# A change to a kernel

A Trainium2 kernel in raw Bass. Each change is traced through the code before it is run; then its result is given, and at the end why.

## The inputs

From the reference program:

~~~python
D_MODEL = 1024
BATCH = 1
SEQ = 512
DEPTH = 1
HEAD_DIM = 64
A_Q_HEADS = 8
A_KV_HEADS = 2
A_GROUP = A_Q_HEADS // A_KV_HEADS
B_GROUPS = ((128, 1), (512, 4), (2048, 16))
B_HEADS_PER_GROUP = 4
B_HEADS = B_HEADS_PER_GROUP * len(B_GROUPS)
GRID_W = 64
ROPE_THETA = 10000.0
Q_BLOCK = 128
N_EXPERTS = 16
EXPERT_FF = 1024
EC_CAPACITY_FACTOR = 2
NORM_EPS = 1e-6
NEG_INF = -1e30
A_Q_W = A_Q_HEADS * HEAD_DIM
A_KV_W = A_KV_HEADS * HEAD_DIM
B_W = B_HEADS * HEAD_DIM
B_OUT_W = B_HEADS_PER_GROUP * HEAD_DIM
N_IN = A_Q_W + 2 * A_KV_W + 3 * B_W + 2 * D_MODEL
kernel_name = "hybrid_gqa2drope_dilated_alibi_ecmoe"
_drawn_inputs = setup_inputs
def setup_inputs(seed: int = 0) -> dict:
    key = jax.random.key(seed)
    ks = jax.random.split(key, 16)
    f32 = jnp.float32
    nrm = lambda k, shape, fan_in: jax.random.normal(k, shape, f32) * (fan_in ** -0.5)
    gain = lambda k, shape: 1.0 + 0.02 * jax.random.normal(k, shape, f32)
    return {
        "x": jax.random.normal(ks[0], (BATCH, SEQ, D_MODEL), f32),
        "norm1_g": gain(ks[1], (DEPTH, D_MODEL)),
        "w_in": nrm(ks[2], (DEPTH, D_MODEL, N_IN), D_MODEL),
        "b_gates": 0.1 * jax.random.normal(ks[3], (DEPTH, 2 * D_MODEL), f32),
        "q_norm_g": gain(ks[4], (DEPTH, HEAD_DIM)),
        "k_norm_g": gain(ks[5], (DEPTH, HEAD_DIM)),
        "w_o_a": nrm(ks[6], (DEPTH, A_Q_W, D_MODEL), A_Q_W),
        "w_o_b": nrm(ks[7], (DEPTH, B_OUT_W, D_MODEL), B_OUT_W),
        "w_out": nrm(ks[8], (DEPTH, D_MODEL, D_MODEL), D_MODEL),
        "norm2_g": gain(ks[9], (DEPTH, D_MODEL)),
        "w_router": nrm(ks[10], (DEPTH, D_MODEL, N_EXPERTS), D_MODEL),
        "w_gate": nrm(ks[11], (DEPTH, N_EXPERTS, D_MODEL, EXPERT_FF), D_MODEL),
        "w_up": nrm(ks[12], (DEPTH, N_EXPERTS, D_MODEL, EXPERT_FF), D_MODEL),
        "w_down": nrm(ks[13], (DEPTH, N_EXPERTS, EXPERT_FF, D_MODEL), EXPERT_FF),
        "normf_g": gain(ks[14], (D_MODEL,)),
    }
def setup_inputs(seed=0):
    import zlib
    import numpy as np
    out = dict(_drawn_inputs(seed))
    spreads = {}
    factors = {'norm1_g': 7.175,
     'b_gates': 7.675,
     'q_norm_g': 8.0,
     'k_norm_g': 8.0,
     'norm2_g': 3.278,
     'normf_g': 2.876}
    for name, (base, spread) in spreads.items():
        noise = np.random.default_rng([zlib.crc32(name.encode()), seed]).standard_normal(out[name].shape)
        drawn = base * np.exp(spread * noise) if base else spread * noise
        out[name] = __import__('jax').numpy.asarray(drawn.astype(out[name].dtype))
    for name, factor in factors.items():
        out[name] = (out[name] * factor).astype(out[name].dtype)
    return out
~~~

## The kernel

This version passes the check below. Parts that the changes do not touch are left out, as marked.

~~~python
import math
from contextlib import ExitStack
import numpy as np
import concourse.bass as bass
from concourse import mybir
ALU = mybir.AluOpType
ACT = mybir.ActivationFunctionType
F32 = mybir.dt.float32
F32R = mybir.dt.float32r
AX = mybir.AxisListType.X
P = 128
SEQ = 512
D = 1024
NT = SEQ // P
KC = D // P
HD = 64
# ... lines 17 to 22 left out
NE = 16
FF = 1024
CAP = 2 * SEQ // NE
# ... lines 26 to 37 left out
RING = 4
SLOTS = 16
FIRST_PARTED, LAST_PARTED = range(8, 14), range(92, 96)
ONCE = (16, 7)
HALF_OUT = D // P // 2
SCALE = HD ** -0.5
SLOPES = [2.0 ** (-8.0 * (i + 1) / B_HEADS) for i in range(B_HEADS)]
# ... lines 45 to 52 left out
def encoder_block(nc, x, norm1_g, w_in, b_gates, q_norm_g, k_norm_g, w_o_a, w_o_b, w_out, norm2_g,
# ... lines 54 to 64 left out
    def sb(name, shape, kib, dt=F32):
        return nc.alloc_sbuf_tensor_at(name, [P] + shape, dt, offset=base + int(kib * KIB))
# ... lines 67 to 76 left out
    W0 = 111.5
# ... lines 78 to 104 left out
    x2 = sb("x2", [NT, D], 80)
# ... lines 106 to 131 left out
    HALF = KC // 2
    PART = HALF // 2
    wide_slot = [sb(f"wslot{i}", [HALF * D], kib) for i, kib in
                 enumerate((W0 + 32, 0, 16, W0 + 48, 32, 64, W0 + 64, W0 + 80))]
    wslot = [wide[:, PART * D * i:PART * D * (i + 1)].rearrange("p (k n) -> p k n", n=D)
             for wide in wide_slot for i in range(2)]
    wslot += [sb(f"wslot_once{i}", [PART, D], 48 + 8 * i) for i in range(2)]
    xn_hi = sb("xn_hi", [NT, D], W0, F32R)
    xn_lo = sb("xn_lo", [NT, D], W0 + 16, F32R)
    xn_raw = [sb(f"xn_raw{i}", [SEQ], kib) for i, kib in enumerate((107.5, 96))]
    y_hi = sb("y_hi", [D], 48, F32R)
    y_lo = sb("y_lo", [D], 52, F32R)
    give = sb("give", [2, SEQ], 56, F32R)
    actT = sb("actT", [2, NT, P], 60)
    xinT = sb("xinT", [KC, 2 * CAP], 96)
    pick = sb("pick", [NT, 2, CAP], 100, F32R)
    act = sb("act", [2, SEQ], 105.5)
# ... lines 149 to 157 stand in the diff
    junk = sb("junk", [2, SEQ], 60)
    g2 = small[:, 8:16]
    g2_rows = small[:, 192:200]
    bg = small[:, 16:32]
    ssq, rstd = small[:, 32:36], small[:, 36:40]
# ... lines 163 to 167 left out
    gq, gk = sb("gq", [HD], W0 + 70), sb("gk", [HD], W0 + 70.25)
    with ExitStack() as ctx:
# ... lines 170 to 172 left out
        bank = [psum[:, i, :] for i in range(8)]
# ... lines 174 to 228 left out
        w_slot_used = [sem(f"w_slot_used{i}") for i in range(SLOTS + len(ONCE))]
# ... lines 230 to 233 left out
        gf_done = sem("gf_done")
# ... lines 235 to 266 left out
        xin_done = sem("xin_done")
# ... lines 268 to 276 left out
        sum_hi_done = sem("sum_hi_done")
        sum_lo_done = sem("sum_lo_done")
        y_hi_done = sem("y_hi_done")
        y_lo_done = sem("y_lo_done")
        scattered = sem("scattered")
        added = sem("added")
        ssq3 = sem("ssq3")
        ssq3_summed = sem("ssq3_summed")
        rstd3 = sem("rstd3")
        gained = sem("gained")
        fin_act_done = sem("fin_act_done")
        fin_done = sem("fin_done")
# ... lines 289 to 299 left out
        NA = A_HEADS * NT
# ... lines 301 to 305 left out
        def wait_probs_free(eng, u):
            before = u - 3 if u < NA else max(u - 3, NA - 1)
            if before >= 0:
                eng.wait_ge(probs_turned, before + 1)
# ... lines 310 to 315 left out
        def tile_summed(eng, c, p=None):
            if p is None:
                p = 2 if c == NT - 1 else 1
            eng.wait_ge(proj_read_dve, N_COL + g_at[("res", p, c)] - RES0 + 1)
        HALVES = [(w, h, e) for e in range(2) for h in range(2) for w in (w_gate, w_up)]
        HALVES += [(w_down, h, e) for e in range(2) for h in range(2)]
        PAIRS = NE // 2
        def part_at(p, matrix, h, e, k):
            return 2 * (len(HALVES) * p + HALVES.index((matrix, h, e))) + k // PART
        def parted(half):
            return half < SLOTS // 2 or half in FIRST_PARTED or half in LAST_PARTED
# ... lines 327 to 332 stand in the diff
        def turn_of(m):
            return tenants[place_of(m)].index(m)
        def wait_part_used(eng, m):
            eng.wait_ge(w_slot_used[place_of(m)], turn_of(m) + 1)
        def wait_place_free(eng, m):
            if turn_of(m):
                eng.wait_ge(w_slot_used[place_of(m)], turn_of(m))
        def wait_part_in(eng, m):
            if m % 2 and not parted(m // 2):
                return
            own = [n for n in tenants[place_of(m)] if n <= m and (n % 2 == 0 or parted(n // 2))]
            eng.wait_ge(w_slot_in[place_of(m)], 16 * len(own))
# ... lines 345 to 349 left out
        def filled_at(plan, g):
            return next(i for i, steps in enumerate(plan) if steps >= KC * (g + 1))
        def q_of(hp, hh, g):
            if hp and g == 0:
                return qB_next[:, hh, :]
# ... lines 355 to 372 stand in the diff
        def xin_count(p, f):
            return 2 * p + f + 2
        def wait_split(eng, n):
            eng.wait_ge(w_split, n + 1)
# ... lines 377 to 381 left out
        def wait_used(eng, n):
            kind, i = strips[n][0:2]
            if kind in "av":
                eng.wait_ge(proj_done, g_at[("tok", kind, i // 2, NT - 1)] + 1)
            elif kind in "qk":
                eng.wait_ge(proj_done, g_at[("col",) + strips[n]] + 1)
            elif kind == "wo":
                eng.wait_ge(branch_done, 2 * (i + 1))
            else:
                eng.wait_ge(proj_done, g_at[("gate", i, int(kind == "gb"))] + 1)
        block = ctx.enter_context(nc.Block())
        @block.sync
        def _(sp):
            def load_x(c):
                sp.dma_start(x_in[:, c, :], x_t[:, c, :]).then_inc(x_tile_in[c], 16)
            def load_strip(n):
                s = strips[n]
                if n >= RING:
                    wait_split(sp, n - RING)
                raw = w_raw[:, n % RING]
                done = w_raw_in[n % RING]
                if s[0] == "wo":
                    cols = slice(P * s[1], P * (s[1] + 1))
                    sp.dma_start(raw[:, 0:OA, :], w_oa_k[:, :, cols]).then_inc(done, 16)
                    sp.dma_start(raw[:, OA:OA + OB, :], w_ob_k[:, :, cols]).then_inc(done, 16)
                    return
                if s[0] == "out":
                    sp.dma_start(raw, w_out_k[:, :, P * s[1]:P * (s[1] + 1)]).then_inc(done, 16)
# ... lines 410 to 416 left out
                sp.dma_start(raw, w_in_k[:, :, col:col + P]).then_inc(done, 16)
# ... lines 418 to 421 left out
            def load_part(m):
                n = PART * D
                place = place_of(m)
                wait_place_free(sp, m)
                sp.dma_start(wslot[place][:, :, :].rearrange("p k n -> p (k n)"),
                             rows_of(m // 2)[:, n * (m % 2):n * (m % 2) + n]).then_inc(w_slot_in[place], 16)
            def load_half(half):
                if parted(half):
                    load_part(2 * half)
                    load_part(2 * half + 1)
                    return
                wait_place_free(sp, 2 * half)
                wait_place_free(sp, 2 * half + 1)
                place = place_of(2 * half)
                sp.dma_start(wide_slot[place // 2][:, :], rows_of(half)).then_inc(w_slot_in[place], 16)
            load_x(0)
            for n in range(len(strips)):
                load_strip(n)
                if n == 1:
                    for c in range(1, NT):
# ... lines 442 to 454 stand in the diff
            load_part(8)
            wait_split(sp, len(strips) - 1)
            load_part(9)
            load_part(10)
            sp.wait_ge(proj_done, len(groups))
            for m in (7, 11, 12, 13, 14, 15, 16, 17):
                load_part(m)
            for half in range(9, len(HALVES) * PAIRS):
# ... lines 463 to 472 stand in the diff
        def _(pool):
            pool.memset(neg_half, -0.5).then_inc(neg_half_set, 1)
            pool.memset(aff_wide[:, :, NE:2 * NE], 0.0).then_inc(masks_set, 1)
            pool.wait_ge(neg_half_set, 1)
            def power(sums, into, n, width, counted, done, first):
                pool.tensor_scalar(into, sums, 1.0 / width, EPS, ALU.mult, ALU.add).then_inc(counted, 1)
                pool.wait_ge(counted, first + 1)
                pool.tensor_tensor(into, into, neg_half[:, 0:n], ALU.pow).then_inc(done, 1)
            def two_part_power(first_sum, second_sum, into, summed, n, begun, b, counted, done, first):
                pool.tensor_scalar(first_sum, first_sum, 1.0 / D, EPS, ALU.mult, ALU.add).then_inc(begun, 1)
                pool.wait_ge(begun, b)
                pool.wait_ge(summed, n)
                pool.tensor_scalar(into, second_sum, 1.0 / D, first_sum, ALU.mult, ALU.add).then_inc(counted, 1)
                pool.wait_ge(counted, first + 1)
                pool.tensor_tensor(into, into, neg_half[:, 0:1], ALU.pow).then_inc(done, 1)
            def rstd_of_x(c):
                pool.wait_ge(sumsq_done, c + 1)
                power(ssq[:, c:c + 1], rstd[:, c:c + 1], 1, D, ms_done, rstd_done, c)
# ... lines 491 to 496 left out
            for c in range(NT):
                pool.wait_ge(sumsq2, c + 1)
                if c == NT - 1:
                    pool.wait_ge(sumsq2, NT + 1)
                    pool.tensor_tensor(ssq[:, c:c + 1], ssq[:, c:c + 1], ssq_half[:, 0:1], ALU.add)\
                        .then_inc(ssq2_summed, 1)
                    pool.wait_ge(ssq2_summed, 1)
                power(ssq[:, c:c + 1], rstd[:, c:c + 1], 1, D, ms_done, rstd2, NT + c)
# ... lines 505 to 508 left out
            pool.memset(same_row[:, :, :, 1:NT], 1.0).then_inc(masks_set, 1)
            for n, (c, h) in enumerate(LOW_BY_POOL):
                pool.wait_ge(xn_copied, n + 1)
                cols = slice(SEQ * h, SEQ * h + SEQ)
                pool.tensor_tensor(xn_lo[:, c, cols], xn_raw[n % 2][:, :], xn_hi[:, c, cols].bitcast(F32),
# ... lines 514 to 520 stand in the diff
        @block.scalar
        def _(act_):
            act_.dma_start(ident[:, :], identity).then_inc(ident_in, 16)
            act_.dma_start(g1_row[0:1, :], norm1_g).then_inc(g1_in, 16)
            def square_x(c):
# ... lines 526 to 530 left out
            def high_hT(c):
                act_.wait_ge(x_turned, c + 1)
                act_.activation(hT_hi[:, :, P * c:P * c + P], turned_two[c % 2], ACT.Copy).then_inc(hT_hi_done, 1)
            def split_hi(n):
                arrived = sum(2 if t[0] == "wo" else 1 for t in strips[n % RING:n + 1:RING])
# ... lines 536 to 542 left out
                raw, hi, _ = parts_of(n)
                act_.activation(hi, raw, ACT.Copy).then_inc(w_hi_done, 1)
# ... lines 545 to 566 left out
            def read_tok(kind, p, c):
# ... lines 568 to 573 left out
                elif p < 2:
                    act_.activation(zA[:, c, 4 * p:4 * p + 4, :], src.rearrange("p (h d) -> p h d", d=HD),
                                    ACT.Copy).then_inc(proj_read_act, 1)
                else:
                    act_.activation(zA[:, c, 8:10, :], src[:, 0:P].rearrange("p (h d) -> p h d", d=HD), ACT.Copy)
                    act_.activation(vA[:, c, :], src[:, P:2 * P], ACT.Copy).then_inc(proj_read_act, 1)
# ... lines 580 to 604 left out
            def soft_exp(u, width, src):
                act_.wait_ge(nmax_done, u + 1)
                wait_probs_free(act_, u)
                act_.activation(probs_of(u)[:, 0:width], src, ACT.Exp, bias=column(nmax, u),
                                scale=1.0 if u < NA else -1.0,
# ... lines 610 to 625 left out
            def high_col(g, hh):
                _, kind, grp, hp = col_groups[g]
# ... lines 628 to 631 left out
                if kind == "q":
                    last = act_.activation(q_of(hp, hh, grp)[half, :], src[half, :], ACT.Copy,
                                           scale=SCALE / SLOPES[2 * hp + hh])
# ... lines 635 to 694 left out
            for j in range(KC):
# ... lines 696 to 710 left out
                act_.activation(mT_hi[:, j, :], m_a[:, :], ACT.Copy).then_inc(m_hi_done, 1)
            for n in range(len(strips) - RING, len(strips)):
                split_hi(n)
            def square_x2(n, c, p, cols, into):
# ... lines 715 to 717 left out
                act_.activation(squares2[:, cols], x2[:, c, cols], ACT.Square, accum_out=into).then_inc(sumsq2, 1)
# ... lines 719 to 735 left out
            def high_xn(c):
                act_.wait_ge(rstd2, c + 1)
                act_.activation(xn_hi[:, c, :].rearrange("p (h k i) -> p h k i", h=2, k=HALF),
                                x2[:, c, :].rearrange("p (h i k) -> p h k i", h=2, k=HALF), ACT.Copy,
                                scale=rstd[:, c:c + 1]).then_inc(xn_hi_done, 1)
            def read_four_parts():
                act_.wait_ge(four_parts_done, 1)
                act_.activation(four_parts[:, :, :].rearrange("p c i -> p (c i)"), bank[logit_bank[1]][:, P:3 * P],
                                ACT.Copy).then_inc(four_parts_read, 1)
            def read_two(c):
                read_four_parts()
            for step, c in ((square_tile, 0), (square_tile, 1), (read_h2, 0), (read_h2, 1), (high_xn, 0),
# ... lines 748 to 750 left out
                step(c)
            act_.wait_ge(proj_done, len(groups))
            for n, (c, h) in enumerate(LOW_BY_POOL):
# ... lines 754 to 759 left out
                act_.activation(xn_raw[n % 2][:, :].rearrange("p (k i) -> p k i", k=HALF),
                                x2[:, c, cols].rearrange("p (i k) -> p k i", k=HALF), ACT.Copy,
                                scale=rstd[:, c:c + 1]).then_inc(xn_copied, 1)
            act_.wait_ge(aff_done, NT)
# ... lines 764 to 770 stand in the diff
                    .then_inc(xin_read, 1)
            def read_xin(p, f):
                act_.wait_ge(gathered, xin_count(p, f))
                act_.wait_ge(xin_turned, xin_count(p, f) - 2)
                act_.activation(xin_of[f][:, :], bank[6 + f][:, :], ACT.Copy).then_inc(xin_read, 1)
            def sigmoid(i):
                wait_part_used(act_, part_at(i // 2, w_gate, 1, i % 2, HALF - 1))
# ... lines 778 to 780 left out
            def read_act(i):
                act_.wait_ge(act_turned, i + 1)
                act_.activation(actT[:, i % 2, :, :],
                                bank[2 * (i % 2)][:, :].rearrange("p (k i) -> p k i", i=P),
                                ACT.Copy).then_inc(actT_done, 1)
            def high_y(p, e):
                wait_part_used(act_, part_at(p, w_down, 1, e, HALF - 1))
                if p and e == 0:
                    act_.wait_ge(added, 8 * p)
                for f in range(2):
                    act_.activation(y_hi[CAP * e:CAP * e + CAP, SEQ * f:SEQ * f + SEQ],
                                    bank[4 + e][CAP * f:CAP * f + CAP, :], ACT.Copy).then_inc(y_hi_done, 1)
# ... lines 793 to 795 left out
            for p in range(PAIRS):
                if p == PAIRS - 1:
                    act_.wait_ge(give_turned, PAIRS)
                    act_.dma_start(gf[0:1, :], normf_g).then_inc(gf_in, 16)
                    act_.activation(ident_r[:, :], ident[:, :], ACT.Copy).then_inc(ident_r_done, 1)
                    high_sum(0)
                    high_sum(1)
                    act_.wait_ge(gf_spread, 1)
                    for f in range(2):
                        act_.activation(gf[:, SEQ * f:SEQ * f + SEQ], bank[2 + f][:, :], ACT.Copy).then_inc(gf_done, 1)
                sigmoid(2 * p)
# ... lines 807 to 812 stand in the diff
                if p + 1 < PAIRS:
                    read_xin(p + 1, 0)
# ... lines 815 to 821 stand in the diff
                        act_.wait_ge(ssq3, n_square - 1)
# ... lines 823 to 833 stand in the diff
                (s_hi, s_lo), (m_hi, m_lo) = stat, mov
                pe.matmul(out_, s_hi, m_hi, start=(k == 0), stop=False)
                pe.matmul(out_, s_hi, m_lo, start=False, stop=False)
                return pe.matmul(out_, s_lo, m_hi, start=False, stop=(k == n_k - 1))
            def keep_clock(n, into=tp[1]):
                for _ in range(n):
                    pe.matmul(into[:, 0:P], ident[:, :], ident[:, :], start=True, stop=True)
# ... lines 841 to 847 left out
            def pp_take(n):
                before = [m for m in range(n) if bank_of[m] == bank_of[n]]
                if before:
                    m = before[-1]
                    if by_act[m]:
                        pe.wait_ge(proj_read_act, sum(by_act[:m + 1]))
                    else:
                        pe.wait_ge(proj_read_dve, m + 1 - sum(by_act[:m + 1]))
            def res_steps(p, c, k0, k1, parts_done=None):
# ... lines 857 to 863 left out
                for k in range(k0, k1):
                    if parts_done is not None:
                        pe.wait_ge(parts_done, k + 1)
                    mm = split_product(bank[bank_of[n]][:, 0:width * P], k, KC, [t[:, k, cols] for t in (mT_hi, mT_lo)],
                                       [w[:, some, k, :] for w in parts])
                if k1 == KC:
                    mm.then_inc(proj_done, 1)
            def tok_steps(group, n0, act_parts, k0, k1):
# ... lines 872 to 878 left out
                for k in range(k0, k1):
                    mm = split_product(bank[bank_of[n]][:, 0:2 * P], k, KC, [t[:, k, cols] for t in act_parts],
                                       [w[:, s:s + 2, k, :] for w in (w_hi, w_lo)])
                if k1 == KC:
                    mm.then_inc(proj_done, 1)
            def tok_group(group, n0, act_parts):
                tok_steps(group, n0, act_parts, 0, KC)
            def col_steps(group, n0, k0, k1):
# ... lines 887 to 890 left out
                for k in range(k0, k1):
                    mm = split_product(bank[bank_of[n]], k, KC, [w[:, n0 % RING, k, :] for w in (w_hi, w_lo)],
                                       [t[:, k, :] for t in (hT_hi, hT_lo)])
                if k1 == KC:
                    mm.then_inc(proj_done, 1)
# ... lines 896 to 913 left out
            def first_group(c):
                s = at[("a", 0)]
                n, cols = g_at[("tok", "a", 0, c)], slice(P * c, P * c + P)
                into = bank[bank_of[n]][:, 0:2 * P]
# ... lines 918 to 932 left out
                for k in range(KC):
                    mm = pe.matmul(into, hT_lo[:, k, cols], w_hi[:, s:s + 2, k, :], start=False, stop=(k == KC - 1))
# ... lines 935 to 939 left out
            for f in range(2):
                mm = pe.matmul(bank[2 + f][:, :], ones[0:1, :], g1_row[0:1, SEQ * f:SEQ * f + SEQ],
# ... lines 942 to 962 left out
            def scores_a(u):
# ... lines 964 to 966 left out
                for v in range(2):
                    mm = pe.matmul(pp[u % 3][:, :], qA[:, h, P * c:P * c + P],
                                   kA[:, h // (A_HEADS // A_KV), v, :], start=(v == 0), stop=(v == 1))
                mm.then_inc(score_done, 1)
            def scores_b(u):
# ... lines 972 to 975 left out
                for g in range(NG):
                    dst = scores_two[u % 2][:, 0:SEQ] if g == 0 else \
                        scores_two[u % 2][:, SEQ + P * (g - 1):SEQ + P * g]
                    for v in range(2):
                        keys = kB[:, head % 2, g, v, :] if g == 0 else kB[:, head % 2, g, v, cols]
                        mm = pe.matmul(dst, q_of(head // 2, head % 2, g)[:, cols], keys, start=(v == 0), stop=(v == 1))
# ... lines 982 to 995 left out
            def values_a(i):
# ... lines 997 to 1000 left out
                for k in range(NT):
                    for hh in range(2):
                        mm = pe.matmul(tp[2][HD * hh:HD * hh + HD, :], vA[:, k, HD * kv:HD * kv + HD],
                                       pT[:, hh, k, :], start=(k == 0), stop=(k == NT - 1))
                mm.then_inc(pv_done, 1)
            def values_b(hp):
# ... lines 1007 to 1013 left out
                for g in range(1, NG):
                    for c in range(NT):
                        for hh in range(2):
                            v0 = HD * (g * B_HPG + 2 * hp + hh)
                            cols = slice(P * c, P * c + P)
                            mm = pe.matmul(tp[2][HD * hh:HD * hh + HD, cols], vB[:, c, v0:v0 + HD],
                                           pT_dil[:, hh, g - 1, cols], start=False, stop=(g == NG - 1),
                                           skip_group_check=True)
# ... lines 1022 to 1074 left out
            for j in range(KC):
# ... lines 1076 to 1084 left out
                for b, (k0, k1) in enumerate(((0, OA), (OA, OA + OB))):
                    for k in range(k0, k1):
                        mm = split_product(tp[2 * (j % 2) + b][:, :], k - k0, k1 - k0,
# ... lines 1088 to 1099 left out
            def route(c, k0=0, k1=KC):
# ... lines 1101 to 1104 left out
                for k in range(k0, k1):
                    mm = pe.matmul(bank[logit_bank[c]][:, 0:NE], h2T[:, c % 2, k, :], w_rt[:, k, :],
# ... lines 1107 to 1109 left out
            def route_two():
# ... lines 1111 to 1113 left out
                for k in range(KC):
                    j = k % 4
                    mm = pe.matmul(bank[logit_bank[1]][32 * j:32 * j + 32, P:3 * P], w_rt_wide[:, k, :],
# ... lines 1117 to 1167 left out
            pe.matmul(bank[1][:, 0:2 * NE], later[:, :], within[:, :, :, NT - 1], start=True, stop=False,
                      skip_group_check=True)
            pe.matmul(bank[1][:, NE:2 * NE], all_rows[:, :], within[:, 0, :, NT - 1], start=False, stop=True,
                      skip_group_check=True).then_inc(route_turned, 1)
            def gather_slots(p, into):
# ... lines 1173 to 1177 left out
                for c in range(NT):
                    mm = pe.matmul(into[:, 0:4], pick[:, c, :, :], aff_parts[:, c, 2 * p:2 * p + 2, :],
                                   start=(c == 0), stop=(c == NT - 1))
                mm.then_inc(slots_gathered, 1)
            def gather_first(c, n):
                cols = slice(2 * P * n, 2 * P * n + 2 * P)
                for part in (xn_hi, xn_lo):
                    mm = pe.matmul(bank[6 + n][:, 0:2 * P], pick[:, c, :, :], part[:, c, cols],
                                   start=(c == 0 and part is xn_hi), stop=(c == NT - 1 and part is xn_lo))
                if c == NT - 1:
                    mm.then_inc(gathered, 1)
# ... lines 1189 to 1194 left out
            def gather(p, f):
                if p >= 2:
                    pe.wait_ge(added, 8 * (p - 1))
                if p == 0:
                    pe.wait_ge(xin_read, 2)
                    pe.wait_ge(xn_lo_pool, 3)
                cols = slice(SEQ * f, SEQ * f + SEQ)
                for c in range(NT):
                    for part in (xn_hi, xn_lo):
                        mm = pe.matmul(bank[6 + f][:, :], pick[:, c, :, :], part[:, c, cols],
                                       start=(c == 0 and part is xn_hi), stop=(c == NT - 1 and part is xn_lo))
                mm.then_inc(gathered, 1)
            def turn_xin(p, f):
                pe.wait_ge(xin_read, xin_count(p, f))
                for k in range(HALF):
                    t = pe.transpose(bank[6 + f][:, P * k:P * k + P], xin_of[f][:, P * k:P * k + P], ident[:, :])
                t.then_inc(xin_turned, 1)
            def turn_pick(p, into):
                for c in range(NT):
                    t = pe.transpose(into[:, P * c:P * c + P],
# ... lines 1215 to 1217 left out
            def gate_up(p, e, between):
                for h in range(2):
                    if p or h:
                        pe.wait_ge(xin_done, xin_count(p, h))
                    if h == 0 and p == PAIRS - 1 and e:
                        pe.wait_ge(gf_done, 2)
                    if h == 0 and p:
                        pe.wait_ge(actT_done, 2 * p - 1 + e)
                        if e == 0:
# ... lines 1227 to 1247 stand in the diff
                    part = act[:, i % 2, :].rearrange("p (i k) -> p k i", k=NT)[:, k, :]
                    t = pe.transpose(bank[2 * (i % 2)][:, P * k:P * k + P], part, ident[:, :])
                t.then_inc(act_turned, 1)
            def down(p, e, between):
                pe.wait_ge(actT_done, 2 * p + e + 1)
                if p:
                    pe.wait_ge(y_lo_done, 4 * (p - 1) + 2 * e + 2)
                    if p < PAIRS - 1 or e == 0:
                        pe.wait_ge(added, 8 * p)
# ... lines 1257 to 1260 left out
                for h in range(2):
                    for k in range(HALF):
                        m = part_at(p, w_down, h, e, k)
                        if k % PART == 0:
                            wait_part_in(pe, m)
                        for f in range(2):
                            mm = pe.matmul(bank[4 + e][CAP * f:CAP * f + CAP, :],
                                           actT[:, e, k, CAP * h:CAP * h + CAP],
                                           wslot[place_of(m)][:, k % PART, SEQ * f:SEQ * f + SEQ],
                                           start=(h == 0 and k == 0), stop=(h == 1 and k == HALF - 1))
                        if k % PART == PART - 1:
                            mm.then_inc(w_slot_used[place_of(m)], 1)
                        between(HALF * h + k)
            def scatter(p, tiles):
                pe.wait_ge(give_done, p + 1)
                pe.wait_ge(y_lo_done, 4 * p + 4)
                for c in tiles:
                    for f in range(2):
                        if c >= 2:
                            pe.wait_ge(added, 8 * p + 2 * (c - 2) + f + 1)
                        elif c and p + 1 < PAIRS:
                            pe.wait_ge(xin_done, xin_count(p + 1, f))
                        for part in (y_hi, y_lo):
                            mm = pe.matmul(bank[added_bank(c, f)][:, :], give[:, p % 2, P * c:P * c + P],
                                           part[:, SEQ * f:SEQ * f + SEQ], start=(part is y_hi), stop=(part is y_lo))
                        mm.then_inc(scattered, 1)
# ... lines 1287 to 1293 left out
                gather_first(c, 1)
            turn_first_xin(0)
            gather_first(NT - 1, 1)
            def between_gates(p):
# ... lines 1298 to 1308 stand in the diff
                    if step == 8 and p == PAIRS - 1:
                        spread_gf()
                    if step == 11 and p == PAIRS - 1:
                        scatter(p - 1, (2, 3))
                return others if p else first
            def spread_gf():
                pe.wait_ge(gf_in, 16)
                pe.wait_ge(ones_row_set, 1)
                pe.wait_ge(give_done, PAIRS)
                for f in range(2):
                    mm = pe.matmul(bank[2 + f][:, :], ones_row[0:1, :], gf[0:1, SEQ * f:SEQ * f + SEQ],
                                   start=True, stop=True)
                mm.then_inc(gf_spread, 1)
            def add_rows(c, f):
                n = SUM_TILES.index(c)
# ... lines 1324 to 1330 stand in the diff
                    if step == 6:
                        if 0 < p < PAIRS - 1:
                            scatter(p - 1, (2, 3))
                        if p == 0:
                            turn_pick(0, bank[4])
                        turn_act(2 * p)
                    if p < PAIRS - 1:
                        return
                    if step == 9:
                        pe.wait_ge(added, 8 * p)
                        add_rows(3, 0)
                    if step == 11:
                        add_rows(3, 1)
                    if step == 13:
                        pe.wait_ge(actT_done, 2 * p + 1)
                        add_rows(0, 0)
                    if step == 15:
                        add_rows(0, 1)
                return turn
            def between_downs(p):
                def turn(step):
# ... lines 1352 to 1355 left out
                    if step == 5:
                        add_rows(1, 1)
                return turn
            def between_second_downs(p):
                def turn(step):
                    if p + 1 < PAIRS:
                        if step == 3:
                            turn_xin(p + 1, 0)
                            turn_xin(p + 1, 1)
                            turn_pick(p + 1, bank[3])
                    elif step == 1:
                        pe.wait_ge(actT_done, 2 * p + 2)
                        add_rows(1, 0)
                return turn
            for p in range(PAIRS):
                gate_up(p, 0, between_gates(p))
                gate_up(p, 1, between_second_gates(p))
                down(p, 0, between_downs(p))
                if p + 1 < PAIRS:
                    turn_act(2 * p + 1)
                    gather_slots(p + 1, bank[1])
# ... lines 1377 to 1389 stand in the diff
            steps = [0]
            def settle(ins):
                ins.then_inc(dve_step, 1)
                steps[0] += 1
                dve.wait_ge(dve_step, steps[0])
            dve.memset(ones[:, :], 1.0).then_inc(ones_set, 1)
            def norm_x(c):
                dve.wait_ge(rstd_done, c + 1)
                dve.wait_ge(g1_spread, 1)
                dve.scalar_tensor_tensor(x_in[:, c, :], x_in[:, c, :], rstd[:, c:c + 1], g1_wide,
                                         ALU.mult, ALU.mult).then_inc(x_normed, 1)
            def low_hT(c):
                dve.wait_ge(hT_hi_done, c + 1)
                cols = slice(P * c, P * c + P)
                dve.tensor_tensor(hT_lo[:, :, cols], turned_two[c % 2], hT_hi[:, :, cols].bitcast(F32),
                                  ALU.subtract).then_inc(hT_lo_done, 1)
            def split_lo(n):
                dve.wait_ge(w_hi_done, n + 1)
                raw, hi, lo = parts_of(n)
                dve.tensor_tensor(lo, raw, hi.bitcast(F32), ALU.subtract).then_inc(w_split, 1)
# ... lines 1410 to 1436 left out
            for c in range(NT):
# ... lines 1438 to 1443 left out
                dve.tensor_reduce(ssqA[:, NH * c:NH * c + NH], t1[:, :, :], AX, ALU.add).then_inc(a_sumsq, 1)
# ... lines 1445 to 1485 left out
            def low_col(g, hh):
                _, kind, grp, hp = col_groups[g]
# ... lines 1488 to 1581 left out
            def add_residual(p, c):
# ... lines 1583 to 1587 left out
                part = x2[:, c, P * first:P * (first + width)]
# ... lines 1589 to 1671 left out
            dve.tensor_tensor_scan(flat[2], flat[0], flat[1], 0.0, ALU.mult, ALU.add).then_inc(within_done, 1)
# ... lines 1673 to 1682 left out
            def make_pick(p, tiles=range(NT)):
                part = slice(tiles[0], tiles[-1] + 1)
# ... lines 1685 to 1689 left out
                dve.tensor_tensor(pick[:, part, :, :], place, own, ALU.is_equal).then_inc(pick_done, 1)
            def read_first_turned(n):
# ... lines 1692 to 1694 left out
                dve.tensor_tensor(xinT[:, 2 * n:2 * n + 2, :],
                                  bank[4 + n][:, 0:2 * P].rearrange("p (k i) -> p k i", i=P), gain, ALU.mult)\
                    .then_inc(xin_done, 1)
            def read_turned_xin(p, f):
                dve.wait_ge(xin_turned, xin_count(p, f))
                gain = g2_rows[:, HALF * f:HALF * f + HALF].unsqueeze(2).to_broadcast([P, HALF, P])
                dve.tensor_tensor(xinT[:, HALF * f:HALF * f + HALF, :],
                                  bank[6 + f][:, :].rearrange("p (k i) -> p k i", i=P), gain, ALU.mult)\
                    .then_inc(xin_done, 1)
# ... lines 1704 to 1710 left out
            def read_give(p, src):
                dve.wait_ge(give_turned, p + 1)
                dve.tensor_copy(give[:, p % 2, :], src[:, :]).then_inc(give_done, 1)
            def activate(i):
                a = act[:, i % 2, :]
                dve.wait_ge(sig_done, i + 1)
                dve.tensor_tensor(a, a, bank[2 * (i % 2)][:, :], ALU.mult).then_inc(silu_half, 1)
                dve.wait_ge(silu_half, i + 1)
                wait_part_used(dve, part_at(i // 2, w_up, 1, i % 2, HALF - 1))
                if i % 2 == 0:
                    dve.wait_ge(slot_aff_done, 4 * (i // 2 + 1))
                dve.scalar_tensor_tensor(a, a, slot_aff[:, i // 2 % 2, i % 2:i % 2 + 1], bank[2 * (i % 2) + 1][:, :],
                                         ALU.mult, ALU.mult).then_inc(act_done, 1)
            def low_y(p, e):
                for f in range(2):
                    dve.wait_ge(y_hi_done, 4 * p + 2 * e + f + 1)
                    rows, cols = slice(CAP * e, CAP * e + CAP), slice(SEQ * f, SEQ * f + SEQ)
                    dve.tensor_tensor(y_lo[rows, cols], bank[4 + e][CAP * f:CAP * f + CAP, :],
                                      y_hi[rows, cols].bitcast(F32), ALU.subtract).then_inc(y_lo_done, 1)
            def add(p, tiles=range(NT)):
                for n in range(2 * tiles[0], 2 * tiles[-1] + 2):
                    c, f = divmod(n, 2)
                    dve.wait_ge(scattered, 8 * p + n + 1)
                    part = x2[:, c, SEQ * f:SEQ * f + SEQ]
                    dve.tensor_tensor(part, part, bank[added_bank(c, f)][:, :], ALU.add).then_inc(added, 1)
            for c in range(NT):
                make_pick(0, [c])
            read_first_turned(0)
            read_first_turned(1)
# ... lines 1740 to 1747 stand in the diff
                if p == PAIRS - 1:
                    add(p - 1, (2, 3))
                if 0 < p < PAIRS - 1:
                    make_pick(p + 1)
                activate(2 * p)
                if p == 0:
                    read_give(0, bank[4])
                    make_pick(1)
                elif p < PAIRS - 1:
                    add(p - 1, (2, 3))
# ... lines 1758 to 1764 stand in the diff
                if p + 1 < PAIRS:
                    read_slots(p + 1, bank[1])
                    for f in range(2):
# ... lines 1768 to 1792 stand in the diff
    f = np.float32
    token = NT * np.arange(P)[:, None] + np.arange(NT)[None, :]
    half = HD // 2
    inv_freq = f(1.0) / (f(ROPE_THETA) ** (np.arange(0, half, 2, dtype=f) / f(half)))
    rope = np.zeros((P, 2, NT, 2, 2, HD // 4), f)
    for a, coord in enumerate((token // GRID_W, token % GRID_W)):
# ... lines 1799 to 1830 left out
~~~

## The check

Each version is built for the chip and then run in the instruction-level simulator with its race detector on. The run must end, and the outputs must be finite and agree with the reference within bounds. A version can fail by a data race, a semaphore race, a deadlock, NaN or inf, wrong values, a read of memory that it has not written, or a refusal by the build. The simulator fills memory that was never written with NaN and refuses most reads of bytes that still belong to an earlier tile.

## Change 1, to the kernel above

~~~diff
--- before.py
+++ after.py
@@ -149,9 +149,9 @@
     xin_next = sb("xin_next", [SEQ], 102)
     xin_of = (xin_next, act[:, 0, :])
     slot_aff = sb("slot_aff", [2, 2], 109.5)
-    sum_hi = sb("sum_hi", [3, D], W0, F32R)
-    sum_lo = sb("sum_lo", [3, D], W0 + 16, F32R)
-    ident_r = sb("ident_r", [P], W0 + 12, F32R)
+    sum_hi = [sb(f"sum_hi{i}", [D], kib, F32R) for i, kib in enumerate((W0, W0 + 4, W0 + 8, 80))]
+    sum_lo = [sb(f"sum_lo{i}", [D], kib, F32R) for i, kib in enumerate((W0 + 16, W0 + 20, W0 + 24, 84))]
+    ident_r = sb("ident_r", [P], W0 + 28, F32R)
     gf = sb("gf", [D], 100)
     ones_row = sb("ones_row", [P], 111)
     fin = sb("fin", [NT, D], W0)
@@ -327,6 +327,8 @@
         def place_of(m):
             if m in ONCE:
                 return SLOTS + ONCE.index(m)
+            if m in (1, 2):
+                return 3 - m
             return (m - sum(n < m for n in ONCE)) % SLOTS
         N_PARTS = 2 * len(HALVES) * PAIRS
         tenants = [[m for m in range(N_PARTS) if place_of(m) == i] for i in range(SLOTS + len(ONCE))]
@@ -355,18 +357,14 @@
             if hp and g == 1:
                 return (oT_hi, oT_lo)[hh][:, OA + 1, :]
             return qB[:, g, hh, :]
-        LAST_PIECES = [(0, 0), (0, 1), (1, 0), (1, 1), (2, 0), (2, 1), (3, 0), (3, 1)]
-        LAST_TILES = [0, 1, 3, 2]
-        OUT_PIECES = [(1, 0), (1, 1), (3, 0), (0, 0), (0, 1), (3, 1), (2, 0), (2, 1)]
-        SUM_BANKS = {0: 0, 1: 2, 3: 6}
+        SUM_BANKS = {0: 0, 1: 2, 3: 6, 2: 4}
         SUM_TILES = list(SUM_BANKS)
+        LAST_PIECES = [(c, f) for c in SUM_TILES for f in range(2)]
+        OUT_PIECES = [(0, 0), (0, 1), (3, 0), (1, 0), (3, 1), (1, 1), (2, 0), (2, 1)]
         def sum_of(c, f):
-            return bank[SUM_BANKS[c] + f] if c in SUM_BANKS else x2[:, c, SEQ * f:SEQ * f + SEQ]
+            return bank[SUM_BANKS[c] + f]
         def wait_sum(eng, c, f):
-            if c in SUM_BANKS:
-                eng.wait_ge(scattered, 8 * (PAIRS - 1) + LAST_PIECES.index((c, f)) + 1)
-            else:
-                eng.wait_ge(added, 8 * (PAIRS - 1) + f + 1)
+            eng.wait_ge(scattered, 8 * (PAIRS - 1) + LAST_PIECES.index((c, f)) + 1)
         LOW_BY_POOL = [(3, 0), (2, 1), (3, 1)]
         def added_bank(c, f):
             return 4 + 2 * (c % 2) + f
@@ -442,13 +440,15 @@
                         load_x(c)
                 if strips[n] == ("wo", 2):
                     sp.wait_ge(pv_done, OA + OB)
-                    load_half(0)
+                    load_part(0)
+                    load_part(2)
                 if strips[n] == ("out", D // P - 1):
                     sp.wait_ge(branch_done, 2 * KC)
                     for c in range(NT):
                         sp.dma_start(x2[:, c, :], x_t[:, c, :]).then_inc(x_again_in[c], 16)
                     sp.wait_ge(proj_done, g_at[("gate", KC - 1, 1)] + 1)
-                    load_half(1)
+                    load_part(1)
+                    load_part(3)
             load_half(2)
             sp.wait_ge(m_lo_done, KC)
             load_part(6)
@@ -463,10 +463,10 @@
                 load_half(half)
             for n, (c, f) in enumerate(OUT_PIECES):
                 cols = slice(SEQ * f, SEQ * f + SEQ)
-                if c == 0:
+                if c == 1:
                     sp.wait_ge(fin_act_done, f + 1)
                 else:
-                    sp.wait_ge(fin_done, sum(t > 0 for t, _ in OUT_PIECES[:n + 1]))
+                    sp.wait_ge(fin_done, sum(t != 1 for t, _ in OUT_PIECES[:n + 1]))
                 sp.dma_start(out_t[:, c, cols], fin[:, c, cols]).then_inc(out_written, 16)
             sp.wait_ge(out_written, 16 * 2 * NT)
         @block.gpsimd
@@ -514,7 +514,7 @@
                                    ALU.subtract).then_inc(xn_lo_pool, 1)
             pool.wait_ge(aff_lo_done, 1)
             pool.memset(ones_row[0:1, :], 1.0).then_inc(ones_row_set, 1)
-            for i, c in enumerate(LAST_TILES):
+            for i, c in enumerate(SUM_TILES):
                 pool.wait_ge(ssq3, 2 * i + 1)
                 two_part_power(ssq_half[:, 2 * c:2 * c + 1], ssq_half[:, 2 * c + 1:2 * c + 2], rstd[:, c:c + 1],
                                ssq3, 2 * i + 2, ssq3_summed, i + 1, ms_done, rstd3, 2 * NT + i)
@@ -764,7 +764,9 @@
             act_.activation(aff_parts[:, :, :, 0], aff[:, :, :], ACT.Copy).then_inc(aff_hi_done, 1)
             def high_sum(c):
                 act_.wait_ge(added, 8 * (PAIRS - 2) + 2 * c + 2)
-                act_.activation(sum_hi[:, SUM_TILES.index(c), :], x2[:, c, :], ACT.Copy).then_inc(sum_hi_done, 1)
+                if c == 2:
+                    act_.wait_ge(sum_lo_done, 1)
+                act_.activation(sum_hi[SUM_TILES.index(c)][:, :], x2[:, c, :], ACT.Copy).then_inc(sum_hi_done, 1)
             def read_first_xin(n):
                 act_.wait_ge(gathered, n + 1)
                 act_.activation(xin_next[:, 2 * P * n:2 * P * n + 2 * P], bank[6 + n][:, 0:2 * P], ACT.Copy)\
@@ -807,6 +809,8 @@
                 if p == PAIRS - 1:
                     high_sum(3)
                 read_act(2 * p)
+                if p == PAIRS - 1:
+                    high_sum(2)
                 sigmoid(2 * p + 1)
                 read_act(2 * p + 1)
                 high_y(p, 0)
@@ -815,7 +819,7 @@
                     read_xin(p + 1, 1)
                 high_y(p, 1)
             n_square = 0
-            for c in LAST_TILES:
+            for c in SUM_TILES:
                 for f in range(2):
                     wait_sum(act_, c, f)
                     if n_square >= 2:
@@ -823,11 +827,11 @@
                     n_square += 1
                     act_.activation(junk[:, f, :], sum_of(c, f), ACT.Square,
                                     accum_out=ssq_half[:, 2 * c + f:2 * c + f + 1]).then_inc(ssq3, 1)
-            act_.wait_ge(gained, 2)
-            act_.wait_ge(rstd3, 1)
+            act_.wait_ge(rstd3, 2)
             for f in range(2):
+                act_.wait_ge(gained, f + 1)
                 cols = slice(SEQ * f, SEQ * f + SEQ)
-                act_.activation(fin[:, 0, cols], fin[:, 0, cols], ACT.Copy, scale=rstd[:, 0:1]).then_inc(fin_act_done, 1)
+                act_.activation(fin[:, 1, cols], fin[:, 1, cols], ACT.Copy, scale=rstd[:, 1:2]).then_inc(fin_act_done, 1)
         @block.tensor
         def _(pe):
             def split_product(out_, k, n_k, stat, mov):
@@ -1227,21 +1231,23 @@
                             pe.wait_ge(slot_aff_done, 4 * (p + 1))
                         else:
                             pe.wait_ge(give_done, p + 1)
-                    for n, w in enumerate((w_gate, w_up)):
-                        for k in range(HALF):
-                            m = part_at(p, w, h, e, k)
-                            if k % PART == 0:
-                                wait_part_in(pe, m)
-                            if m < 2 and k % PART == 0:
-                                pe.wait_ge(xin_done, m + 1)
-                            for f in range(2):
-                                mm = pe.matmul(bank[2 * e + n][CAP * f:CAP * f + CAP, :],
-                                               xinT[:, HALF * h + k, CAP * e:CAP * e + CAP],
-                                               wslot[place_of(m)][:, k % PART, SEQ * f:SEQ * f + SEQ],
-                                               start=(h == 0 and k == 0), stop=(h == 1 and k == HALF - 1))
-                            if k % PART == PART - 1:
-                                mm.then_inc(w_slot_used[place_of(m)], 1)
-                            between(2 * HALF * h + HALF * n + k)
+                    steps = [(n, k) for n in range(2) for k in range(HALF)]
+                    if p == e == h == 0:
+                        steps.sort(key=lambda step: step[1] // PART)
+                    for step, (n, k) in enumerate(steps):
+                        m = part_at(p, (w_gate, w_up)[n], h, e, k)
+                        if k % PART == 0:
+                            wait_part_in(pe, m)
+                        if p == e == h == 0 and k % PART == 0:
+                            pe.wait_ge(xin_done, k // PART + 1)
+                        for f in range(2):
+                            mm = pe.matmul(bank[2 * e + n][CAP * f:CAP * f + CAP, :],
+                                           xinT[:, HALF * h + k, CAP * e:CAP * e + CAP],
+                                           wslot[place_of(m)][:, k % PART, SEQ * f:SEQ * f + SEQ],
+                                           start=(h == 0 and k == 0), stop=(h == 1 and k == HALF - 1))
+                        if k % PART == PART - 1:
+                            mm.then_inc(w_slot_used[place_of(m)], 1)
+                        between(2 * HALF * h + step)
             def turn_act(i):
                 pe.wait_ge(act_done, i + 1)
                 for k in range(NT):
@@ -1298,11 +1304,12 @@
                 def first(step):
                     if step == 1:
                         turn_first_xin(1)
-                    if step == 3:
+                    if step == 5:
+                        gather(0, 1)
+                    if step == 6:
+                        turn_xin(0, 1)
+                    if step == 9:
                         gather_slots(0, bank[5])
-                        gather(0, 1)
-                    if step == 5:
-                        turn_xin(0, 1)
                 def others(step):
                     if step == 5:
                         scatter(p - 1, (0, 1))
@@ -1324,7 +1331,7 @@
                 pe.wait_ge(ident_r_done, 1)
                 pe.wait_ge(sum_lo_done, n + 1)
                 for part in (sum_hi, sum_lo):
-                    pe.matmul(sum_of(c, f), ident_r[:, :], part[:, n, SEQ * f:SEQ * f + SEQ],
+                    pe.matmul(sum_of(c, f), ident_r[:, :], part[n][:, SEQ * f:SEQ * f + SEQ],
                               start=(part is sum_hi), stop=False, skip_group_check=True)
             def between_second_gates(p):
                 def turn(step):
@@ -1377,13 +1384,17 @@
                     gather(p + 1, 0)
                     gather(p + 1, 1)
                 down(p, 1, between_second_downs(p))
-            for n, (c, f) in enumerate(LAST_PIECES):
+            pe.wait_ge(y_lo_done, 4 * (PAIRS - 1) + 2)
+            add_rows(2, 0)
+            for c, f in LAST_PIECES:
                 pe.wait_ge(y_lo_done, 4 * (PAIRS - 1) + 2 + f + 1)
-                into = sum_of(c, f) if c in SUM_BANKS else bank[4 + f]
+                if (c, f) == (2, 0):
+                    pe.wait_ge(y_lo_done, 4 * PAIRS)
+                    add_rows(2, 1)
                 for part in (y_hi, y_lo):
-                    mm = pe.matmul(into[:, :], give[:, (PAIRS - 1) % 2, P * c:P * c + P],
-                                   part[:, SEQ * f:SEQ * f + SEQ], start=(part is y_hi and c not in SUM_BANKS),
-                                   stop=(part is y_lo), skip_group_check=True)
+                    mm = pe.matmul(sum_of(c, f), give[:, (PAIRS - 1) % 2, P * c:P * c + P],
+                                   part[:, SEQ * f:SEQ * f + SEQ], start=False, stop=(part is y_lo),
+                                   skip_group_check=True)
                 mm.then_inc(scattered, 1)
         @block.vector
         def _(dve):
@@ -1740,8 +1751,8 @@
             dve.wait_ge(aff_hi_done, 1)
             dve.tensor_tensor(aff_parts[:, :, :, 1], aff[:, :, :], aff_parts[:, :, :, 0].bitcast(F32),
                               ALU.subtract).then_inc(aff_lo_done, 1)
+            read_turned_xin(0, 1)
             read_slots(0, bank[5])
-            read_turned_xin(0, 1)
             for p in range(PAIRS):
                 if p:
                     add(p - 1, (0, 1))
@@ -1758,7 +1769,9 @@
                 if p == PAIRS - 1:
                     for n, c in enumerate(SUM_TILES):
                         dve.wait_ge(sum_hi_done, n + 1)
-                        dve.tensor_tensor(sum_lo[:, n, :], x2[:, c, :], sum_hi[:, n, :].bitcast(F32), ALU.subtract)\
+                        if c == 2:
+                            dve.wait_ge(sum_lo_done, 2)
+                        dve.tensor_tensor(sum_lo[n][:, :], x2[:, c, :], sum_hi[n][:, :].bitcast(F32), ALU.subtract)\
                             .then_inc(sum_lo_done, 1)
                 activate(2 * p + 1)
                 low_y(p, 0)
@@ -1768,25 +1781,24 @@
                         read_turned_xin(p + 1, f)
                     read_give(p + 1, bank[3])
                 low_y(p, 1)
-            dve.wait_ge(gf_done, 2)
-            for f in range(2):
+            def gain_second(f):
                 cols = slice(SEQ * f, SEQ * f + SEQ)
-                wait_sum(dve, 0, f)
-                dve.wait_ge(ssq3, f + 1)
-                dve.tensor_tensor(fin[:, 0, cols], sum_of(0, f), gf[:, cols], ALU.mult).then_inc(gained, 1)
-            for f in range(2):
-                part = x2[:, 2, SEQ * f:SEQ * f + SEQ]
-                dve.wait_ge(scattered, 8 * (PAIRS - 1) + LAST_PIECES.index((2, f)) + 1)
-                dve.tensor_tensor(part, part, bank[4 + f][:, :], ALU.add).then_inc(added, 1)
-            for i, c in enumerate(LAST_TILES):
-                if c == 0:
-                    continue
-                dve.wait_ge(rstd3, i + 1)
+                wait_sum(dve, 1, f)
+                dve.wait_ge(ssq3, 2 + f + 1)
+                dve.tensor_tensor(fin[:, 1, cols], sum_of(1, f), gf[:, cols], ALU.mult).then_inc(gained, 1)
+            def finish(c):
+                dve.wait_ge(rstd3, SUM_TILES.index(c) + 1)
                 for f in range(2):
                     cols = slice(SEQ * f, SEQ * f + SEQ)
                     wait_sum(dve, c, f)
                     dve.scalar_tensor_tensor(fin[:, c, cols], sum_of(c, f), rstd[:, c:c + 1], gf[:, cols],
                                              ALU.mult, ALU.mult).then_inc(fin_done, 1)
+            dve.wait_ge(gf_done, 2)
+            gain_second(0)
+            finish(0)
+            gain_second(1)
+            finish(3)
+            finish(2)
 _INS = ["x", "norm1_g", "w_in", "b_gates", "q_norm_g", "k_norm_g", "w_o_a", "w_o_b", "w_out", "norm2_g",
         "w_router", "w_gate", "w_up", "w_down", "normf_g"]
 def shape_constants():
~~~

### Trace

1. Hunks in order.
- Allocations: `sum_hi`/`sum_lo` become lists of four, the fourth at 80 and 84 KiB; `ident_r` moves to W0+28.
- `place_of`: parts 1 and 2 swap places.
- `SUM_BANKS` gains tile 2 on banks 4 and 5; `LAST_PIECES`, `OUT_PIECES`, `sum_of` and `wait_sum` change with it.
- sp: loads parts 0, 2, then 1, 3; the output waits count tiles other than 1.
- Pool: loops over `SUM_TILES`.
- ACT: `high_sum(2)` is added; tile 1 replaces tile 0 in the final scaling.
- PE: `gate_up` order, the `first` steps, `add_rows` indexing, the final loop with `add_rows(2, f)`.
- DVE: `read_turned_xin(0, 1)` precedes `read_slots`; a fourth `sum_lo`; `gain_second` and `finish`.

2. Part places. HALF=4 and PART=2, so parts 0,1 are gate e0 h0 and parts 2,3 are up e0 h0. Places 0,1 are W0+32..W0+48; places 2,3 are 0..16 KiB. Now part 0 goes to place 0, part 2 to place 1, part 1 to place 2, part 3 to place 3. The early loads 0 and 2 fill exactly the bytes `load_half(0)` filled, and 1 and 3 fill those of `load_half(1)`, at the same points of the sp queue. The regions and the waits before them are unchanged.

3. Do the slot counts hold? With ONCE=(16,7), m=18 gives place 0, 19 gives 1, 20 gives 2. Tenants of place 1 start [2, 19], of place 2 [1, 20]. `wait_part_in` for m=1: half 0 is parted, own=[1], 16. For m=2: 16. For m=19: 2 is even and half 9 is in FIRST_PARTED, 32. For m=20: 1 belongs to parted half 0, so it counts, 32. `load_part(19)` waits for `w_slot_used[1]` >= 1, the use of part 2. Every count matches an increment, and each place has its own semaphore.

4. First gate trip. `steps` sorted by k//2: (0,0),(0,1),(1,0),(1,1),(0,2),(0,3),(1,2),(1,3); parts 0,2,1,3. `xin_done` waits: 1,1,2,2. `turn_first_xin(1)` runs after step 1, ahead of the first wait for 2 at step 4. Accumulation: bank 0 starts at step 0, bank 1 at step 2, in different banks; f=0 and f=1 use partitions 0-63 and 64-127, different quadrants. The Trainium skill's PSUM page says `first_mm` clears one bank over the written quadrants, so interleaving banks harms no partial sum. For other trips 4n+k keeps the old order and the old `between` numbers.

5. Bank 1 is now started at step 2 rather than 4. Is the routing result there still unread? The code that reads it is left out; the DVE picks, the gather and `xin_done` >= 1 come after the route results in the dataflow, and step 0 already waits for that count. No printed line shows a later reader.

6. The `first` steps: gather(0,1) at 5, turn_xin(0,1) at 6, gather_slots at 9. At step 8 (h=1) PE waits for `xin_done` >= xin_count(0,1)=3. The third increment is `read_turned_xin(0, 1)`, which needs `xin_turned` 3 from step 6, which needs `xin_read` 3 from ACT, which needs `gathered` 3 from step 5. Would DVE be stuck in `read_slots` with slots gathered only at step 9? The change moved `read_turned_xin(0, 1)` ahead of it, so DVE reaches it first. Then step 9 feeds `read_slots`, and `activate(0)` waits for `slot_aff_done` 4 after it. No cycle.

7. Bank 5 in that stretch: `read_first_turned(1)` reads it for `xin_done` 2, and gather_slots comes after `xin_done` 3. The next writer, down(0,1), waits for `actT_done` 2, which follows `activate(1)`, behind `read_slots` on DVE. Ordered.

8. SBUF of the sums. x2 tiles sit at 80, 84, 88, 92. `sum_hi[3]` (80..84) covers x2 tile 0; `sum_lo[3]` (84..88) covers tile 1. `high_sum(2)` waits for `added` 54 (48+6, the second half of tile 2) and `sum_lo_done` 1. That increment follows DVE's read of tile 0, which itself waited for ACT's `sum_hi_done` 1. The DVE write at 84 waits for `sum_hi_done` 4 (past ACT's read of tile 1) and `sum_lo_done` 2 (past its own). Does anything read x2 tile 0 or 1 later? The final squares and `finish` use `sum_of`, now always a bank. Closed.

9. `ident_r` at W0+28..28.5 lies in `xn_lo`, above `sum_lo[2]` (W0+24..28) and below W0+32. Its write follows `give_turned` 8, from turn_pick(7) inside down(6,1), after gather(7,0) and gather(7,1) on PE. The TensorE page says matmuls complete in program order, so xn_lo is dead. `fin` tile 3 (W0+12..16) no longer covers it, so the late `add_rows(2, 1)` finds it whole.

10. Cycle on pair 7? ACT: high_sum 0, 1, sigmoid(14), high_sum(3), read_act(14), high_sum(2), sigmoid(15). DVE: activate(14), then sum_lo for 0, 1, 3, 2, then activate(15). read_act(14) needs turn_act(14) at step 6 of the second gates, which needs only activate(14). `add_rows(3, 0)` at step 9 needs `sum_lo_done` 3, given before DVE waits for `sum_hi_done` 4. high_sum(2) needs 1. All waits are met.

11. Banks 4 and 5. `add_rows(2, 0)` follows `y_lo_done` 28+2=30: low_y(7,0) has read both halves of bank 4, after high_y's two writes through `y_hi_done`. down(7,1) writes bank 5 only. `add_rows(2, 1)` follows 32, so bank 5's reads are finished. Each starts with `start=True` and the later y products use `start=False`, with no start in that bank between. The value is x2 + y as required; `sum_lo_done` 4 is supplied in step 10.

12. Tail. Pieces are tiles 0,1,3,2, `scattered` 57..64. `gain_second(f)` waits for `scattered` 59+f and `ssq3` 3+f, past ACT's square of bank 2+f. `finish(0)` waits for `rstd3` 1, which needs `ssq3` 2; `finish(3)` for 3, `finish(2)` for 4: ACT has left each bank. ACT waits for `rstd3` 2, the index of tile 1, and `gained` f+1. `fin` tiles 0, 1, 2 overlay `sum_hi[0..2]`; their PE reads precede piece 57 on PE.

13. Outputs: `fin_done` is raised as (0,0),(0,1),(3,0),(3,1),(2,0),(2,1). sp waits over OUT_PIECES: 1, 2, 3, act 1, 4, act 2, 5, 6. Each names its piece. Nothing waits for the removed `added` 57 and 58.

14. Weighing: no fault was found. The riskiest new access is the fourth pair of sums over x2 tiles 0 and 1, closed by `act_.wait_ge(sum_lo_done, 1)` and `dve.wait_ge(sum_lo_done, 2)`; next is the bank 4/5 reuse, closed by the waits for `y_lo_done` 30 and 32. Residual doubt lies in omitted waits of `gather_slots` and readers of bank 1. The forecast is a pass.

Verdict before the run: it passes the check (chance of passing: 88 in 100).

### Result

The version passed the check. It also gave the right result on a Trainium2 chip.

## Why change 1 passed

A near version failed with a data race:

~~~text
RaceCondition: Single-core race (core 0)
WRITE(fin_149) without proper synchronization with prior op READ(ident_r_146) which is PE instruction #3526, but this WRITE is only synchronized with PE instructions through #3524.
Prior Instruction I-5995 :  PE Matmult out=[dt.float32@psum_set+2560:[[4096, 128], [1, 512]]] in=[dt.float32r@sum_lo3_145_set+512:[[1024, 128], [1, 512]], dt.float32r@ident_r_146_set:[[128, 128], [1, 128]]] start_tensor_calc=False stop_tensor_calc=False tile_size=(128, 128) tile_position=(0, 0) 
[cut]
~~~

From that version to this one:

~~~diff
--- before.py
+++ after.py
@@ -152,5 +152,5 @@
     sum_hi = [sb(f"sum_hi{i}", [D], kib, F32R) for i, kib in enumerate((W0, W0 + 4, W0 + 8, 80))]
     sum_lo = [sb(f"sum_lo{i}", [D], kib, F32R) for i, kib in enumerate((W0 + 16, W0 + 20, W0 + 24, 84))]
-    ident_r = sb("ident_r", [P], W0 + 12, F32R)
+    ident_r = sb("ident_r", [P], W0 + 28, F32R)
     gf = sb("gf", [D], 100)
     ones_row = sb("ones_row", [P], 111)
~~~

The tightest reuse is `ident_r` against `fin` tile 3. The final loop now calls `add_rows(2, 1)` just before piece (2, 0), so `ident_r` is read after pieces 57 to 62. `finish(3)` on DVE waits for `rstd3` 3 and `scattered` 61 and 62, none of which covers that read.

In the near version `ident_r` stood at `W0 + 12`, the first 128 columns of `fin[:, 3]`. The message names the read: PE #3526 writes PSUM offset 2560 (bank 5, since 5 × 512 = 2560) from `sum_lo3` offset 512, which is `add_rows(2, 1)`. The write was synchronized only through #3524, likely the last matmul of piece (3, 1). The writer is likely the f = 0 instruction of `finish(3)`.

`ident_r = sb("ident_r", [P], W0 + 28, F32R)` removes the overlap. `fin` ends at W0 + 16 and `sum_lo[2]` at W0 + 28, and the surrounding `xn_lo` is dead after the last gathers. In the kernel before the change, W0 + 12 was safe because every `add_rows` stood ahead of piece 57 on PE.

The rule comes from the code and the message: a wait covers only PE work up to its increment.

The trace in hindsight. The forecast was right. Step 9 decided it: it places `ident_r` at W0+28..28.5, clear of `fin` tile 3, and names the late `add_rows(2, 1)` as the read at stake. It does not spell out that `finish(3)` could run before that read, and step 14 ranks the x2 overlay and banks 4 and 5 above it; the near run shows the danger at `ident_r`. Step 5 rests on left-out lines for the readers of bank 1, and step 14 admits the same for the waits of `gather_slots`. The simulator pass leaves no race there in the simulated run, and the chip separately gave the right result.

To carry over. When a change moves an operand's last read later on PE, check every buffer overlaid on each of its operands, constants such as an identity included. The overlaying write must be ordered behind that read, for example by a wait for an increment on that matmul or a later one, or the addresses must be disjoint.
